# A change to a kernel

A Trainium2 kernel in raw Bass. Each change is traced through the code before it is run; then its result is given, and at the end why.

## The inputs

From the reference program:

~~~python
D_MODEL = 1024
BATCH = 1
SEQ = 256
DEPTH = 1
N_MEM = 256
ATTN_HEADS = 8
HEAD_DIM = 64
D_ATTN = ATTN_HEADS * HEAD_DIM
D_CONV = D_MODEL - D_ATTN
CONV_WIDTH = 31
Q_BLOCK = 128
MEM_HEADS = 4
MEM_HEAD_DIM = D_MODEL // MEM_HEADS
N_GROUPS = 4
EXPERTS_PER_GROUP = 8
N_EXPERTS = N_GROUPS * EXPERTS_PER_GROUP
TOP_K_IN_GROUP = 2
D_EXPERT = D_MODEL // 2
EPS = 1e-6
OFF_Q = 0
OFF_K = OFF_Q + D_ATTN
OFF_V = OFF_K + D_ATTN
OFF_F = OFF_V + D_ATTN
OFF_C = OFF_F + ATTN_HEADS
D_IN = OFF_C + 2 * D_CONV
DEPTH_2 = 2
N_A = DEPTH_2 // 2
N_B = DEPTH_2 - N_A
D_FF = 2816
LRU_WIDTH = D_MODEL
LRU_BLOCKS = 4
LRU_BW = LRU_WIDTH // LRU_BLOCKS
CONV_W = 4
LRU_C = 8.0
N_HEADS = 16
D_ATTN_2 = N_HEADS * HEAD_DIM
_drawn_inputs = setup_inputs
def setup_inputs(seed=0):
    out = dict(first_inputs(seed))
    for name, value in second_inputs(seed + 1).items():
        if name != "x":
            out[name + "_2"] = value
    return out
def setup_inputs(seed=0):
    import zlib
    import numpy as np
    out = dict(_drawn_inputs(seed))
    spreads = {}
    factors = {'b_glu': 2.73,
     'b_dw': 3.006,
     'conv_ln_b': 3.836,
     'norm_mem_g': 4.067,
     'mem_norm_g': 4.84,
     'b_route_group': 13.028,
     'b_route_expert': 8.0,
     'ffn1_norm_2': 8.0,
     'mix_norm_2': 4.137,
     'a_b_r_2': 8.0,
     'a_b_i_2': 8.0,
     'kv_norm_2': 13.921,
     'k_norm_2': 23.426,
     'q_norm_2': 22.182,
     'ffn2_norm_2': 8.0,
     'a_conv_b_2': 2.877}
    for name, (base, spread) in spreads.items():
        noise = np.random.default_rng([zlib.crc32(name.encode()), seed]).standard_normal(out[name].shape)
        drawn = base * np.exp(spread * noise) if base else spread * noise
        out[name] = __import__('jax').numpy.asarray(drawn.astype(out[name].dtype))
    for name, factor in factors.items():
        out[name] = (out[name] * factor).astype(out[name].dtype)
    return out
~~~

## The kernel

This version passes the check below. Parts that the changes do not touch are left out, as marked.

~~~python
from contextlib import ExitStack
import numpy as np
import concourse.bass as bass
from concourse import mybir
F32 = mybir.dt.float32
F32R = mybir.dt.float32r
I32 = mybir.dt.int32
ACT = mybir.ActivationFunctionType
ALU = mybir.AluOpType
AX = mybir.AxisListType
P = 128
T = 256
TT = T // P
D = 1024
DC = D // P
EPS = 1e-6
BIG = 1e30
HEADS, DH = 8, 64
DA = HEADS * DH
AC = DA // P
TAPS = 31
# ... lines 22 to 24 left out
E = GROUPS * PER
# ... lines 26 to 29 left out
NL = GROUPS + E
# ... lines 31 to 40 left out
UNITS = 3
# ... lines 42 to 49 left out
NCONST = columns(CONSTS, [
# ... lines 51 to 53 left out
NVEC = columns(VECTORS, [
    ("norm_mix", 8), ("b_glu", 8), ("w_dw", TAPS * 4), ("b_dw", 4), ("ln_g", 4), ("ln_b", 4),
# ... lines 56 to 96 left out
        self.n, self.bank, self.engine, self.emptied, self.before = n, bank, engine, emptied, before
class Plan:
    def __init__(self):
# ... lines 100 to 106 left out
        self.ufirst = {}
# ... lines 108 to 110 left out
        for i, engine in enumerate(engines):
# ... lines 112 to 124 left out
    def unit(self, stage, piece, kind, index, freed):
        self.ufirst.setdefault(stage, len(self.units))
# ... lines 127 to 145 left out
def make_plan():
# ... lines 147 to 153 left out
    p.add("memv", ["act"] * 4)
    p.add("wout", ["dve"] * 8)
# ... lines 156 to 183 left out
    at = p.stream_values("memv", at)
    at = p.stream("wout", at)
# ... lines 186 to 233 left out
def two_blocks(nc, xT, memT, consts, keys, vectors, w_forget, w_route, stream, ffn, w_gate, w_up, w_down, out):
    plan = make_plan()
    sources = {"stream": stream, "ffn": ffn, "gate": w_gate, "up": w_up, "down": w_down}
    with ExitStack() as ctx:
# ... lines 238 to 242 left out
        X = sb("X", [P, DC, T])
        B1 = sb("B1", [P, DC, T])
        B2 = sb("B2", [P, DC, T])
        B3 = sb("B3", [P, DC, T])
# ... lines 247 to 256 left out
        C = sb("C", [P, NCONST])
        V = sb("V", [P, NVEC])
        wf = sb("wf", [P, DC, HEADS])
        wr = sb("wr", [P, DC, NL])
# ... lines 261 to 296 left out
        disp = B3[:, 4, :].rearrange("p (t e s) -> p t e s", t=TT, e=2)
        comb = B3[:, 5, :].rearrange("p (t e s) -> p t e s", t=TT, e=2)
        back = B3[:, 6, :]
# ... lines 300 to 303 left out
        Y = B3[:, 0:4, :].rearrange("p a t -> p (a t)")
        htok = B1[:, :, :].rearrange("p a t -> p (a t)").rearrange("p (t d) -> p t d", t=TT)
        ps = ctx.enter_context(nc.psum_tensor("ps", [P, 8, 512], F32))
        def bank(b):
            return ps[:, b, :]
        def const(name):
            at, n = CONSTS[name]
            return C[:, at:at + n]
        def vec(name, i=0):
            at, _ = VECTORS[name]
            return V[:, at + i:at + i + 1]
# ... lines 315 to 318 left out
        inputs_loaded = [sem(f"input{i}_loaded") for i in range(7)]
# ... lines 320 to 367 left out
        headroot = sem("headroot")
        head_ready = sem("head_ready")
        z_done = sem("z_done")
        z_ready = sem("z_ready")
        sigmoids = sem("sigmoids")
        products = sem("products")
        w_ready = sem("w_ready")
        w_turned = sem("w_turned")
        w_copied = sem("w_copied")
        so_done = sem("so_done")
        router_exp = sem("router_exp")
        router_in = sem("router_in")
        chosen_ready = sem("chosen_ready")
        maxrank_in = sem("maxrank_in")
        npass_ready = sem("npass_ready")
        stored = sem("stored")
        class Moe:
            def __init__(self, tag):
                self.disp_ready = sem(f"{tag}disp_ready")
                self.gathered = sem(f"{tag}gathered")
                self.xg_ready = sem(f"{tag}xg_ready")
                self.comb_turned = sem(f"{tag}comb_turned")
                self.back_ready = sem(f"{tag}back_ready")
                self.hidden_done = sem(f"{tag}hidden_done")
                self.esilu_ready = sem(f"{tag}esilu_ready")
                self.eprod_ready = sem(f"{tag}eprod_ready")
                self.hidden_turned = sem(f"{tag}hidden_turned")
                self.ehid_ready = sem(f"{tag}ehid_ready")
                self.y_done = sem(f"{tag}y_done")
                self.y_ready = sem(f"{tag}y_ready")
                self.spread_done = sem(f"{tag}spread_done")
                self.spread_taken = sem(f"{tag}spread_taken")
        hot, cold = Moe("main_"), Moe("more_")
        cold_loaded = sem("more_loaded")
        shifted = sem("ranks_shifted")
        by_name = {"tile_done": tile_done, "hidden_done": hot.hidden_done, "y_done": hot.y_done,
                   "down_done": down_done, "gu_done": gu_done, "lo_ready": lo_ready, "unit_read": unit_read}
        block = ctx.enter_context(nc.Block())
        def slot_of(stage, j):
            n = plan.first[stage] + j
            return n % SLOTS
        def wait_piece(eng, stage, j):
            n = plan.first[stage] + j
            eng.wait_ge(loaded[n % SLOTS], plan.pieces[n][4])
        def piece(stage, j, k):
            return ring[:, slot_of(stage, j), :].rearrange("p (k n) -> p k n", k=k)
        def wait_taken(eng, tile):
            eng.wait_ge(taken[tile.engine], tile.emptied)
        def unit_views(u):
            n, kind, index, _ = plan.units[u]
            w = ring[:, n % SLOTS, :]
            hi, lo = Wh[:, u % UNITS, :], Wl[:, u % UNITS, :]
            if kind == "columns":
                shape = lambda a: a.rearrange("p (k n) -> p k n", k=DC)
                return shape(w)[:, :, index * P:(index + 1) * P], shape(hi), shape(lo)
            return w[:, index * UNIT:(index + 1) * UNIT], hi, lo
        def moe_slots(n0=0):
            return [(plan.first["moe"] + j) % SLOTS for j in range(SLOTS)]
        S_G0, S_G1, S_U0, S_U1, S_D0, S_D1 = moe_slots()
        MOE_BASE = {(plan.first["moe"] + j) % SLOTS: plan.pieces[plan.first["moe"] + j][4] - 16 for j in range(SLOTS)}
        @block.sync
        def _(sp):
            def load(n):
                source, index, floats, _, _ = plan.pieces[n]
                if n >= SLOTS:
# ... lines 433 to 438 stand in the diff
            with sp.Fori(1, PAIRS) as n:
                for j, (source, e) in enumerate(MOE_ORDER):
                    s = (plan.first["moe"] + j) % SLOTS
                    if j < 4:
                        sp.wait_ge(hot.hidden_done, 2 * n - 1 + j // 2)
                    else:
                        sp.wait_ge(hot.y_done, 2 * n)
                    sp.dma_start(ring[:, s, :], source[2 * n + e]).then_inc(loaded[s], 16)
            sp.wait_ge(npass_ready, 1)
            passes = sp.value_load(npass[0:1, 0:1], min_val=1, max_val=4)
            with sp.If(passes > 1):
                sp.wait_ge(hot.y_done, E)
                with sp.Fori(1, passes) as q:
                    with sp.Fori(0, PAIRS) as n:
                        sp.wait_ge(cold.y_done, (q - 1) * E + 2 * n + 1)
                        for j, (source, e) in enumerate(MOE_ORDER):
                            s = (plan.first["moe"] + j) % SLOTS
                            sp.dma_start(ring[:, s, :], source[2 * n + e]).then_inc(cold_loaded, 16)
                sp.wait_ge(chosen_ready, 2)
            start = plan.first["ffn0"]
            def ffn_loads(which):
                base = plan.first[f"ffn{which}"]
                head = SLOTS + (FC - SLOTS) % SLOTS
                for j in range(head):
                    load(base + j)
                with sp.Fori(0, (FC - head) // SLOTS) as i:
                    for j in range(SLOTS):
                        n = base + head + j
                        sp.wait_ge(lo_ready, 3 * SLOTS * i + plan.pieces[n - SLOTS][3][1])
                        sp.dma_start(ring[:, n % SLOTS, 0:FPIECE], ffn[6 * i + FC * which + head + j]).then_inc(loaded[n % SLOTS], 16)
            n = start
            for which in range(4):
                while n < plan.first[f"ffn{which}"]:
                    load(n)
                    n += 1
                ffn_loads(which)
                n += FC
            last = plan.stage["ffn3"]
            for b in range(4):
                wait_taken(sp, last[b])
                sp.dma_start(out[:, 2 * b * T:(2 * b + 2) * T], X[:, 2 * b:2 * b + 2, :].rearrange("p c t -> p (c t)")).then_inc(stored, 16)
            sp.wait_ge(stored, 4 * 16)
        @block.gpsimd
        def _(pool):
            pool.memset(zin[:, :, 0:PAD], 0.0).then_inc(prepared, 1)
            pool.memset(rank[:, :, :], -1.0).then_inc(prepared, 1)
            pool.memset(gates[:, :, :], 0.0).then_inc(prepared, 1)
            pool.wait_ge(inputs_loaded[0], 16)
            for n in range(len(NORMS)):
                pool.wait_ge(ms_ready, n + 1)
                if n:
                    pool.wait_ge(diag_ready, TT * n)
                pool.tensor_tensor(rs[:, :], ms[:, :], const("neghalf"), ALU.pow).then_inc(rs_ready, 1)
        @block.scalar
        def _(act):
            steps = [0]
            act.nop().then_inc(hot.y_ready, 1)
            act.nop().then_inc(hot.back_ready, 1)
            def step(ins):
# ... lines 498 to 507 stand in the diff
                plus = (lambda v, k: v) if i is None else (lambda v, k: k * i + v)
                n = plan.units[u][0]
                if wait_load:
                    act.wait_ge(loaded[n % SLOTS], plus(plan.pieces[n][4], load_step))
                if u >= UNITS:
                    name, value = plan.units[u - UNITS][3]
                    act.wait_ge(by_name[name], plus(value, freed_step))
                w, hi, _ = unit_views(u)
                act.activation(hi, w, ACT.Copy).then_inc(hi_ready, 1)
            def split_upto(limit):
                while ucursor[0] < min(limit, len(plan.units)):
                    split_unit(ucursor[0])
                    ucursor[0] += 1
            def high(name, src, ready, chunks=range(DC)):
                for c in chunks:
                    ready(c)
                    act.activation(Hh[:, c, :], src(c), ACT.Copy).then_inc(hh_ready, 1)
            def when_normed(name):
                return lambda c: act.wait_ge(normed, NORM[name][2] + c + 1)
            def chunk(buf):
                return lambda c: buf[:, c, :]
            def squares(name, src, ready, dst=H):
                n, chunks, base = NORM[name]
                if n:
                    act.wait_ge(msum_done, n)
                for c in range(chunks):
                    ready(c)
                    act.activation(dst[:, c, :], src(c), ACT.Square).then_inc(square_done, 1)
            def take(stage, i, dst, func=ACT.Copy, scale=1.0, bias=None, cols=T, rows=P):
                t = plan.stage[stage][i]
                act.wait_ge(tile_done, t.n + 1)
                extra = {} if bias is None else {"bias": bias}
                act.activation(dst, bank(t.bank)[0:rows, 0:cols], func, scale=scale, **extra).then_inc(taken["act"], 1)
            squares("mix", chunk(X), lambda c: act.wait_ge(inputs_loaded[2], 16))
            high("mix", chunk(H), when_normed("mix"))
            split_upto(UNITS)
            act.wait_ge(inputs_loaded[1], 16)
            act.wait_ge(taken["dve"], plan.stage["forget"][0].emptied)
            step(act.activation(small[0:HEADS, 1, :], small[0:HEADS, 0, :], ACT.Abs))
            step(act.activation(small[0:HEADS, 1, :], small[0:HEADS, 1, :], ACT.Exp, scale=-1.0))
            act.activation(small[0:HEADS, 2, :], small[0:HEADS, 1, :], ACT.Ln, bias=1.0).then_inc(forget_exp, 1)
            at = VECTORS["lam"][0]
            step(act.activation(spl[:, 0, :], V[:, at:at + DC], ACT.Abs))
            step(act.activation(spl[:, 0, :], spl[:, 0, :], ACT.Exp, scale=-1.0))
            act.activation(spl[:, 1, :], spl[:, 0, :], ACT.Ln, bias=1.0).then_inc(lam_ready, 1)
            u0 = plan.ufirst["glu"]
            for c in range(AC):
                t = plan.stage["glu"][2 * c]
                act.wait_ge(tile_done, t.n + 1)
                act.activation(zin[:, 4 + c, PAD:PAD + T], bank(t.bank)[:, 0:T], ACT.Sigmoid, bias=vec("b_glu", 4 + c)).then_inc(taken["act"], 1)
                split_upto(u0 + 2 * c + 2 + UNITS)
            squares("mem", chunk(B3), lambda c: act.wait_ge(inputs_loaded[3], 16), dst=B1)
            def take_all(stage, dst, **more):
                for m in range(len(plan.stage[stage])):
                    take(stage, m, dst(m), **more)
                    split_upto(plan.ufirst[stage] + m + 1 + UNITS)
            def take_values(stage, dst):
                u0 = plan.ufirst[stage]
                for m in range(len(plan.stage[stage])):
                    if m % TT == 0:
                        split_upto(u0 + 2 * m + 3 + UNITS)
                    take(stage, m, dst(m), cols=512)
# ... lines 570 to 573 left out
            high("mem", chunk(B3), when_normed("mem"))
            split_upto(plan.ufirst["memk"] + UNITS)
            memv = B2[:, :, :].rearrange("p c t -> p (c t)").rearrange("p (t d) -> p t d", t=TT)
            take_all("memk", lambda m: B1[:, m, :])
            act.wait_ge(hl_ready, SPLIT["mem"] + DC)
            act.dma_start(B3[:, 4:8, :].rearrange("p c t -> p (c t)"), keys).then_inc(inputs_loaded[6], 16)
            def mem_dst(m):
                return memv[:, m % 2, (m // 2) * 512:(m // 2 + 1) * 512]
            take_values("memv", mem_dst)
            split_upto(plan.ufirst["wout"] + UNITS)
            def softmax_exp(g, src, widths):
# ... lines 585 to 588 left out
                for t, w in enumerate(widths):
                    act.activation(prob(g)[:, at:at + w], src[:, at:at + w], ACT.Exp, bias=negmax[:, g % 2, t:t + 1],
# ... lines 591 to 595 left out
            for s in range(HEADS + 3):
# ... lines 597 to 600 left out
                if s >= 4 and s % 2 == 0:
                    j = (s - 4) // 2
                    act.wait_ge(o_done, j + 1)
                    act.activation(B3[:, j, :], bank(7)[:, 0:T], ACT.Copy).then_inc(o_copied, 1)
            squares("attn", lambda c: B3[:, c, :], lambda c: act.wait_ge(o_copied, c + 1))
            high("mixed", chunk(B5), when_normed("attn"), range(AC))
            squares("conv", lambda c: B5[:, 4 + c, :], lambda c: act.wait_ge(centred, c + 1), dst=B3[:, 4:8, :])
# ... lines 608 to 613 left out
            def squares_behind(name, stage, cap=None):
                u0 = plan.ufirst[stage]
                cap = cap or len(plan.units)
                def ready(c):
                    if c:
                        split_upto(min(cap, u0 + c + UNITS))
                    residual(stage)(c)
                squares(name, chunk(X), ready)
                split_upto(min(cap, u0 + DC + UNITS))
            squares_behind("memq", "wout")
# ... lines 624 to 634 left out
            squares_behind("moe", "mo", plan.ufirst["ffn0"])
# ... lines 636 to 678 left out
            squares("final", lambda c: X[:, c, :], after_moe)
            def swiglu(which):
                u0, base = plan.ufirst[f"ffn{which}"], FC * which
# ... lines 682 to 705 left out
                split_upto(u0 + 3 * FC + 2)
            def squares_ffn(name, which):
                squares(name, chunk(X), residual_ffn(which))
                split_upto(plan.ufirst[f"ffn{which}"] + 3 * FC + UNITS)
            def residual_ffn(which):
                return lambda c: wait_taken(act, plan.stage[f"ffn{which}"][c // 2])
            squares("ffn0", chunk(X), when_normed("final"))
            split_upto(plan.ufirst["ffn0"] + UNITS)
# ... lines 714 to 718 left out
            for m in range(8):
                take("r", m, B3[:, m, :], func=ACT.Sigmoid, bias=vec("b_r", m))
# ... lines 721 to 724 left out
            for m in range(8):
                act.activation(B5[:, m, :], B3[:, m, :], ACT.Tanh, scale=spl[:, 3, m:m + 1]).then_inc(decay_ready, 1)
            for m in range(8):
                act.wait_ge(decay_ready, m + 1)
                act.activation(B3[:, m, :], B3[:, m, :], ACT.Exp, scale=spl[:, 3, m:m + 1]).then_inc(decay_ready, 1)
            split_upto(plan.ufirst["gate"] + 1 + UNITS)
# ... lines 731 to 740 left out
            def head_norm(stage, dst, base):
                def root(m):
                    act.wait_ge(headsum_done, base + m + 1)
                    if base + m >= 2:
                        act.wait_ge(head_ready, base + m - 1)
                    act.activation(work[:, 2 + m % 2, 0:T], bank(4 + m % 2)[:, 0:T], ACT.Sqrt, scale=1.0 / DH,
                                   bias=const("eps")).then_inc(headroot, 1)
                for m in range(8):
                    t = plan.stage[stage][m]
                    act.wait_ge(tile_done, t.n + 1)
                    act.activation(dst[:, m, :], bank(t.bank)[:, 0:T], ACT.Copy).then_inc(headsq, 1)
# ... lines 752 to 754 left out
                    split_upto(plan.ufirst[stage] + m + 1 + UNITS)
# ... lines 756 to 762 left out
            split_upto(plan.ufirst["ffn2"] + UNITS)
# ... lines 764 to 766 left out
            head_norm("bq", B3, 8)
# ... lines 768 to 786 left out
        def _(pe):
# ... lines 788 to 822 left out
            def project(stage, name=None, after=None):
                u0, tiles = plan.ufirst[stage], plan.stage[stage]
# ... lines 825 to 836 left out
            def values(stage):
                u0, tiles = plan.ufirst[stage], plan.stage[stage]
# ... lines 839 to 858 left out
            pe.wait_ge(inputs_loaded[0], 16)
            norm("mix", H)
            t = plan.stage["forget"][0]
            pe.wait_ge(inputs_loaded[4], 16)
            for c in range(DC):
                pe.wait_ge(normed, NORM["mix"][2] + c + 1)
                last = pe.matmul(bank(t.bank)[0:HEADS, 0:T], wf[:, c, :], H[:, c, :], start=(c == 0), stop=(c == DC - 1))
# ... lines 866 to 872 left out
            values("memv")
            v1 = B5[:, 0:4, :].rearrange("p c t -> p (c t)").rearrange("p (t d) -> p t d", t=TT)
            memv = B2[:, :, :].rearrange("p c t -> p (c t)").rearrange("p (t d) -> p t d", t=TT)
            keyside = B3[:, 4:8, :]
# ... lines 877 to 913 left out
            for c in range(AC):
                pe.wait_ge(conv_step, 4 * (TAPS - 1) + c + 1)
                last = pe.matmul(bank(5)[:, 0:T], ones, B5[:, 4 + c, :], start=(c == 0), stop=(c == AC - 1))
            last.then_inc(mean_done, 1)
            norm("conv", B3[:, 4:8, :])
            project("wout", "mixed")
# ... lines 920 to 922 left out
            for s in range(MH + 2):
# ... lines 924 to 941 left out
                if s >= 2:
# ... lines 943 to 946 left out
                    for c in range(2):
                        for kt in range(TT):
                            f0 = (2 * (s - 2) + c) * P
                            last = pe.matmul(bank(7)[:, c * T:(c + 1) * T], memv[:, kt, f0:f0 + P],
# ... lines 951 to 962 left out
            pe.wait_ge(inputs_loaded[5], 16)
            for tt in range(TT):
                for c in range(DC):
                    last = pe.matmul(bank(t.bank)[:, tt * NL:(tt + 1) * NL], H[:, c, tt * P:(tt + 1) * P], wr[:, c, :],
# ... lines 967 to 1063 left out
            def swiglu(which):
                u0, tiles, name = plan.ufirst[f"ffn{which}"], plan.stage[f"ffn{which}"], f"ffn{which}"
# ... lines 1066 to 1082 left out
                            by_low(bank(4 + g)[:, 0:T], unit_at(g, j), name if g == 0 else None).then_inc(gu_done, 1)
                def down_of(j, i=None, first=False, final=False):
                    u = unit_at(2, j)
                    wait_split(u, i)
                    hidden_value = FC * which + j + 1
                    pe.wait_ge(hidl_ready, hidden_value if i is None else 6 * i + hidden_value)
                    hi, lo = Wh[:, u % UNITS, :], Wl[:, u % UNITS, :]
                    for m in range(DC):
                        if first and m % 2 == 0:
                            open_tile(tiles[m // 2])
                        o, w = bank(m // 2)[:, (m % 2) * T:(m % 2 + 1) * T], slice(m * P, (m + 1) * P)
                        pe.matmul(o, hi[:, w], hidh[:, j % 2, :], start=(first and m % 2 == 0), stop=False, skip_group_check=True)
                        pe.matmul(o, lo[:, w], hidh[:, j % 2, :], start=False, stop=False, skip_group_check=True)
                        last = pe.matmul(o, hi[:, w], hidl[:, j % 2, :], start=False, stop=final, skip_group_check=True)
                        if final and m % 2:
                            last.then_inc(tile_done, 1)
                    if not final:
                        last.then_inc(down_done, 1)
                gate_up(0)
                gate_up(1)
                down_of(0, first=True)
                with pe.Fori(0, 3) as i:
                    for j in range(2, 8):
                        gate_up(j, i)
                        down_of(j - 1, i)
                for j in range(20, FC):
                    gate_up(j)
                    down_of(j - 1)
                down_of(FC - 1, final=True)
            norm("ffn0", H)
            swiglu(0)
            norm("lru", H)
            project("rec", "lru")
            wait_piece(pe, "r", 0)
            w = ring[:, slot_of("r", 0), :].rearrange("p (g n k m) -> p g n k m", g=2, n=NB, k=2)
            for g, stage in enumerate(["r", "i"]):
                for m, t in enumerate(plan.stage[stage]):
                    open_tile(t)
                    for k in range(2):
                        pe.wait_ge(xconv_ready, 2 * (m // 2) + k + 1)
                        last = pe.matmul(bank(t.bank)[:, 0:T], w[:, g, m // 2, k, (m % 2) * P:(m % 2 + 1) * P], B1[:, 2 * (m // 2) + k, :],
                                         start=(k == 0), stop=(k == 1))
                    last.then_inc(tile_done, 1)
            project("gate")
            project("aout", "aout")
            norm("ffn1", H)
            swiglu(1)
            norm("kv", H)
            def headsum(stage, base, m):
                pe.wait_ge(taken["act"], plan.stage[stage][m].emptied)
                if base + m >= 2:
                    pe.wait_ge(headroot, base + m - 1)
                pe.matmul(bank(4 + m % 2)[:, 0:T], const("headsum"), work[:, m % 2, 0:T], start=True, stop=True).then_inc(headsum_done, 1)
            def project_heads(stage, base, name):
                def after(m):
                    if m:
                        headsum(stage, base, m - 1)
                project(stage, name, after)
                headsum(stage, base, 7)
            project_heads("kvk", 0, "kv")
            values("kvv")
# ... lines 1144 to 1153 stand in the diff
                    pe.matmul(bank(4 + s % 2)[:, P:3 * P], B3[r0:r0 + DH, c, P:T], B1[r0:r0 + DH, c, :], start=True, stop=True).then_inc(z_done, 1)
                if 2 <= s < SH + 2:
                    h = s - 2
                    pe.wait_ge(w_ready, 2 * h + 2)
                    if h:
                        pe.wait_ge(w_copied, h)
                    turn(weight(h), w_turned)
                if s >= 3:
                    h = s - 3
                    pe.wait_ge(w_copied, h + 1)
                    if h % 2 == 0 and h:
                        pe.wait_ge(hl_ready, SPLIT["sticko"] + h // 2)
                    last = weigh(h, memv, turned_prob(h % 2))
                    if h % 2:
                        last.then_inc(so_done, 1)
            project("bo", "sticko")
            norm("ffn3", H)
            swiglu(3)
        @block.vector
        def _(dve):
            steps = [0]
            def step(ins):
                ins.then_inc(vstep, 1)
                steps[0] += 1
                dve.wait_ge(vstep, steps[0])
            ucursor = [0]
            def split_unit(u, i=None):
                dve.wait_ge(hi_ready, u + 1 if i is None else 18 * i + u + 1)
                w, hi, lo = unit_views(u)
                dve.tensor_tensor(lo, w, hi.bitcast(F32), ALU.subtract).then_inc(lo_ready, 1)
            def split_upto(limit, between=None):
                while ucursor[0] < min(limit, len(plan.units)):
                    split_unit(ucursor[0])
                    ucursor[0] += 1
                    if between:
                        between()
            lows = [0]
            def low(name, src, chunks=range(DC)):
                lows[0] = SPLIT[name] + chunks[-1] + 1
                for c in chunks:
                    dve.wait_ge(hh_ready, SPLIT[name] + c + 1)
                    dve.tensor_tensor(Hl[:, c, :], src(c), Hh[:, c, :].bitcast(F32), ALU.subtract).then_inc(hl_ready, 1)
            def norm(name, src, dst, gain, width=D):
                n, chunks, base = NORM[name]
                dve.wait_ge(msum_done, n + 1)
                if n:
                    dve.wait_ge(rs_ready, n)
                dve.tensor_scalar(ms[:, :], bank(6)[:, 0:TT], 1.0 / width, EPS, ALU.mult, ALU.add).then_inc(ms_ready, 1)
                dve.wait_ge(rs_ready, n + 1)
                if n:
                    dve.wait_ge(rbcast_done, n)
                for t in range(TT):
                    dve.tensor_scalar(diag[:, t * P:(t + 1) * P], ident, rs[:, t:t + 1], None, ALU.mult).then_inc(diag_ready, 1)
                dve.wait_ge(rbcast_done, n + 1)
                if lows[0]:
                    dve.wait_ge(hl_ready, lows[0])
                for c in range(chunks):
                    dve.scalar_tensor_tensor(out=dst(c), in0=src(c), scalar=gain(c), in1=bank(7)[:, 0:T],
                                             op0=ALU.mult, op1=ALU.mult).then_inc(normed, 1)
            def chunk(buf, first=0):
                return lambda c: buf[:, first + c, :]
            def gain(name):
                return lambda c: vec(name, c)
            def add_tile(stage, m):
                t = plan.stage[stage][m]
                dve.wait_ge(tile_done, t.n + 1)
                dve.tensor_tensor(X[:, m, :], bank(t.bank)[:, 0:T], X[:, m, :], ALU.add).then_inc(taken["dve"], 1)
            def add_all(stage, cap=None):
                cap = cap or len(plan.units)
                for m in range(8):
                    add_tile(stage, m)
                    split_upto(min(cap, plan.ufirst[stage] + m + UNITS))
            dve.wait_ge(inputs_loaded[0], 16)
            dve.wait_ge(inputs_loaded[1], 16)
            dve.wait_ge(inputs_loaded[2], 16)
            norm("mix", chunk(X), chunk(H), gain("norm_mix"))
            low("mix", chunk(H))
            split_upto(UNITS)
            t = plan.stage["forget"][0]
            dve.wait_ge(tile_done, t.n + 1)
            dve.wait_ge(hl_ready, SPLIT["mix"] + DC)
            dve.tensor_scalar(small[0:HEADS, 0, :], bank(t.bank)[0:HEADS, 0:T], vec("b_forget")[0:HEADS, :], None, ALU.add).then_inc(taken["dve"], 1)
            dve.wait_ge(forget_exp, 1)
            step(dve.scalar_tensor_tensor(out=small[0:HEADS, 3, :], in0=small[0:HEADS, 0, :], scalar=0.0, in1=small[0:HEADS, 2, :],
                                          op0=ALU.min, op1=ALU.subtract))
            queryside = const("queryside")
            step(dve.tensor_tensor_scan(queryside[0:HEADS, :], const("scan1")[0:HEADS, :], small[0:HEADS, 3, :], 0.0, ALU.mult, ALU.add))
            step(dve.tensor_copy(queryside[DH:DH + HEADS, :], queryside[0:HEADS, :]))
            at = VECTORS["lam"][0]
            dve.wait_ge(lam_ready, 1)
            step(dve.tensor_scalar(spl[:, 2, :], V[:, at:at + DC], -1.0, 0.0, ALU.mult, ALU.max))
            step(dve.tensor_tensor(spl[:, 2, :], spl[:, 2, :], spl[:, 1, :], ALU.add))
            dve.tensor_scalar(spl[:, 3, :], spl[:, 2, :], -8.0, None, ALU.mult).then_inc(lam_ready, 1)
            step(dve.tensor_scalar(qg[:, :], vec("q_gain"), DH ** -0.5, None, ALU.mult))
            dve.wait_ge(prepared, 1)
            for c in range(AC):
                split_upto(plan.ufirst["glu"] + 2 * c + 1 + UNITS)
                dve.wait_ge(taken["act"], plan.stage["glu"][2 * c].emptied)
                t = plan.stage["glu"][2 * c + 1]
                dve.wait_ge(tile_done, t.n + 1)
                dve.scalar_tensor_tensor(out=zin[:, c, PAD:PAD + T], in0=bank(t.bank)[:, 0:T], scalar=vec("b_glu", c), in1=zin[:, 4 + c, PAD:PAD + T],
                                         op0=ALU.add, op1=ALU.mult).then_inc(taken["dve"], 1)
            split_upto(plan.ufirst["glu"] + 8 + UNITS)
            dve.wait_ge(taken["dve"], plan.stage["glu"][7].emptied)
            conv = [0]
            def convolve(steps):
                for _ in range(steps):
                    k, c = conv[0] // AC, conv[0] % AC
                    if k == TAPS:
                        return
                    conv[0] += 1
                    z = zin[:, c, PAD - TAPS + 1 + k:PAD - TAPS + 1 + k + T]
                    if k == 0:
                        ins = dve.tensor_scalar(B5[:, 4 + c, :], z, vec("w_dw", 4 * k + c), vec("b_dw", c), ALU.mult, ALU.add)
                    else:
                        dve.wait_ge(conv_step, 4 * k + c - 3)
                        ins = dve.scalar_tensor_tensor(out=B5[:, 4 + c, :], in0=z, scalar=vec("w_dw", 4 * k + c), in1=B5[:, 4 + c, :],
                                                       op0=ALU.mult, op1=ALU.add)
                    ins.then_inc(conv_step, 1)
            dve.wait_ge(inputs_loaded[3], 16)
# ... lines 1274 to 1281 stand in the diff
            for a in range(2):
                for j in range(4):
# ... lines 1284 to 1289 stand in the diff
                at = 0
                for t, w in enumerate(widths):
                    dve.tensor_scalar(prob(g)[:, at:at + w], prob(g)[:, at:at + w], rowinv[:, g % 2, t:t + 1], None, ALU.mult).then_inc(prob_ready, 1)
                    at += w
            for s in range(HEADS + 1):
                if s < HEADS:
                    dve.wait_ge(score_done, s + 1)
                    if s >= 3:
                        dve.wait_ge(turned, s - 2)
                    dve.tensor_tensor(prob(s), bank(4 + s % 2)[:, 0:3 * P], const("causal"), ALU.add).then_inc(score_read, 1)
                    dve.wait_ge(score_read, s + 1)
                    step(dve.tensor_reduce(negmax[:, s % 2, 0:1], prob(s)[:, 0:P], AX.X, ALU.max, negate=True))
# ... lines 1302 to 1307 stand in the diff
                dve.scalar_tensor_tensor(out=B5[:, 4 + c, :], in0=bank(5)[:, 0:T], scalar=-1.0 / DA, in1=B5[:, 4 + c, :],
                                         op0=ALU.mult, op1=ALU.add).then_inc(centred, 1)
            low("mixed", chunk(B5), range(AC))
            norm("conv", chunk(B5, 4), chunk(B5, 4), gain("ln_g"), width=DA)
            low("mixed", chunk(B5), range(AC, DC))
            add_all("wout")
            norm("memq", chunk(X), chunk(H), gain("norm_mem"))
            low("memq", chunk(H))
            split_upto(plan.ufirst["mo"] + UNITS)
            def low_heads(j):
                dve.wait_ge(hh_ready, SPLIT["memo"] + 2 * j + 2)
                c = slice(2 * j, 2 * j + 2)
                dve.tensor_tensor(Hl[:, c, :].rearrange("p c t -> p (c t)"), bank(7),
                                  Hh[:, c, :].rearrange("p c t -> p (c t)").bitcast(F32), ALU.subtract).then_inc(hl_ready, 2)
            for s in range(MH + 1):
                g = HEADS + s
                if s < MH:
                    dve.wait_ge(score_done, g + 1)
                    dve.tensor_reduce(negmax[:, g % 2, :], bank(4 + g % 2).rearrange("p (t k) -> p t k", t=TT), AX.X, ALU.max,
                                      negate=True).then_inc(max_ready, 1)
                if s >= 1:
                    softmax_scale(g - 1, [T, T])
                if s >= 2:
                    low_heads(s - 2)
            low_heads(MH - 1)
            add_all("mo", plan.ufirst["ffn0"])
            norm("moe", chunk(X), chunk(H), gain("norm_ffn"))
            t = plan.stage["route"][0]
            dve.wait_ge(tile_done, t.n + 1)
            at = VECTORS["b_route"][0]
            dve.tensor_tensor(lg[:, :, :], bank(t.bank)[:, 0:TT * NL].rearrange("p (t n) -> p t n", t=TT),
                              V[:, at:at + NL].unsqueeze(1).to_broadcast([P, TT, NL]), ALU.add).then_inc(taken["dve"], 1)
            dve.wait_ge(taken["dve"], t.emptied)
            def over(ap, n):
                return ap.unsqueeze(2).to_broadcast([P, TT, n])
            def first(name, n):
                return const(name).unsqueeze(1).to_broadcast([P, TT, n])
            def top1(dist, n, name, score, best, onehot):
                step(dve.tensor_scalar(score, dist, 0.0, None, ALU.is_ge))
                step(dve.tensor_tensor(score, score, first(name, n), ALU.mult))
                step(dve.tensor_reduce(best, score, AX.X, ALU.max))
                step(dve.tensor_tensor(onehot, score, over(best, n), ALU.is_equal))
            step(dve.tensor_reduce(r1[:, 0, :], lg[:, :, 0:GROUPS], AX.X, ALU.max))
            dve.tensor_tensor(r4[:, 0, :, :], lg[:, :, 0:GROUPS], over(r1[:, 0, :], GROUPS), ALU.subtract).then_inc(router_in, 1)
            dve.wait_ge(router_in, 1)
            gsel = r4[:, 3, :, :]
            top1(r4[:, 0, :, :], GROUPS, "first4", r4[:, 2, :, :], r1[:, 1, :], gsel)
            step(dve.tensor_tensor(pick32[:, :, :, :].rearrange("p t j g -> p t g j"),
                                   lg[:, :, GROUPS:NL].rearrange("p t (g j) -> p t g j", g=GROUPS),
                                   gsel.unsqueeze(3).to_broadcast([P, TT, GROUPS, PER]), ALU.mult))
            step(dve.tensor_reduce(r8[:, 0, :, :], pick32[:, :, :, :], AX.X, ALU.add))
            step(dve.tensor_reduce(r1[:, 3, :], r8[:, 0, :, :], AX.X, ALU.max))
            step(dve.tensor_tensor(r8[:, 1, :, :], r8[:, 0, :, :], over(r1[:, 3, :], PER), ALU.subtract))
            oh1, oh2 = r8[:, 3, :, :], r8[:, 6, :, :]
            top1(r8[:, 1, :, :], PER, "first8", r8[:, 2, :, :], r1[:, 4, :], oh1)
            step(dve.scalar_tensor_tensor(out=r8[:, 4, :, :], in0=oh1, scalar=-BIG, in1=r8[:, 1, :, :], op0=ALU.mult, op1=ALU.add))
            dve.tensor_reduce(r1[:, 5, :], r8[:, 4, :, :], AX.X, ALU.max).then_inc(router_in, 1)
            dve.wait_ge(router_in, 2)
            step(dve.tensor_tensor(r8[:, 5, :, :], r8[:, 4, :, :], over(r1[:, 5, :], PER), ALU.subtract))
            top1(r8[:, 5, :, :], PER, "first8", r8[:, 2, :, :], r1[:, 4, :], oh2)
            step(dve.tensor_tensor(r8[:, 7, :, :], oh1, oh2, ALU.add))
# ... lines 1369 to 1372 left out
            step(dve.tensor_reduce(r1[:, 2, :], r4[:, 1, :, :], AX.X, ALU.add))
# ... lines 1374 to 1391 left out
            dve.tensor_reduce(mr[:, 0:1], rank[:, :, :].rearrange("p t e -> p (t e)"), AX.X, ALU.max).then_inc(maxrank_in, 1)
            t = plan.stage["maxrank"][0]
            dve.wait_ge(tile_done, t.n + 1)
            dve.tensor_reduce(mrow[0:1, 0:1], bank(t.bank)[0:1, 0:P], AX.X, ALU.max).then_inc(taken["dve"], 1)
            dve.wait_ge(taken["dve"], t.emptied)
            step(dve.tensor_scalar(mrow[0:1, 4:8], const("passes")[0:1, :], mrow[0:1, 0:1], None, ALU.is_le))
            step(dve.tensor_reduce(mrow[0:1, 1:2], mrow[0:1, 4:8], AX.X, ALU.add))
# ... lines 1399 to 1411 left out
            def collect(S, k):
                for r in range(4):
                    dve.wait_ge(S.spread_done, 4 * k + r + 1)
                    xs = X[:, 2 * r:2 * r + 2, :].rearrange("p c t -> p (c t)")
# ... lines 1416 to 1452 left out
            norm("final", chunk(X), chunk(X), gain("final"))
            def swiglu(which):
                u0, base = plan.ufirst[f"ffn{which}"], FC * which
# ... lines 1456 to 1480 left out
                split_upto(u0 + 3 * FC + 2)
                for b, t in enumerate(plan.stage[f"ffn{which}"]):
                    dve.wait_ge(tile_done, t.n + 1)
                    xs = X[:, 2 * b:2 * b + 2, :].rearrange("p c t -> p (c t)")
                    dve.scalar_tensor_tensor(out=xs, in0=bank(b), scalar=0.5, in1=xs, op0=ALU.mult, op1=ALU.add).then_inc(taken["dve"], 1)
            norm("ffn0", chunk(X), chunk(H), gain("ffn1_0"))
            split_upto(plan.ufirst["ffn0"] + UNITS)
            low("ffn0", chunk(H))
            swiglu(0)
            norm("lru", chunk(X), chunk(H), gain("mix_0"))
            low("lru", chunk(H))
            split_upto(plan.ufirst["rec"] + UNITS)
            for m in range(8):
# ... lines 1494 to 1505 left out
                split_upto(plan.ufirst["rec"] + m + 1 + UNITS)
# ... lines 1507 to 1510 left out
            for m in range(8):
# ... lines 1512 to 1515 left out
                step(dve.tensor_tensor(square, B3[:, m, :], B3[:, m, :], ALU.mult))
                dve.scalar_tensor_tensor(out=B5[:, m, :], in0=square, scalar=1.0, in1=B5[:, m, :],
                                         op0=ALU.add, op1=ALU.mult).then_inc(ssq_ready, 1)
            u0 = plan.ufirst["gate"]
            split_upto(u0 + 1 + UNITS)
            for m in range(8):
                dve.wait_ge(root_ready, m + 1)
                step(dve.tensor_tensor(B4[:, m, :], B4[:, m, :], B5[:, m, :], ALU.mult))
                step(dve.tensor_tensor_scan(B5[:, m, :], B3[:, m, :], B4[:, m, :], 0.0, ALU.mult, ALU.add))
                split_upto(u0 + m + 1 + UNITS)
# ... lines 1526 to 1529 left out
            norm("ffn1", chunk(X), chunk(H), gain("ffn2_0"))
            low("ffn1", chunk(H))
            split_upto(plan.ufirst["ffn1"] + UNITS)
            swiglu(1)
            norm("kv", chunk(X), chunk(H), gain("kv"))
            low("kv", chunk(H))
            split_upto(plan.ufirst["kvk"] + UNITS)
            dve.wait_ge(hl_ready, SPLIT["kv"] + DC)
            for c in range(DC):
                dve.scalar_tensor_tensor(out=H[:, c, :], in0=X[:, c, :], scalar=vec("ffn1_1", c), in1=bank(7)[:, 0:T],
                                         op0=ALU.mult, op1=ALU.mult).then_inc(renormed, 1)
            def head_norm(stage, dst, base, g):
                for m in range(8):
                    split_upto(plan.ufirst[stage] + m + 1 + UNITS)
                    dve.wait_ge(headroot, base + m + 1)
# ... lines 1545 to 1547 left out
                    dve.scalar_tensor_tensor(out=dst[:, m, :], in0=dst[:, m, :], scalar=g, in1=r, op0=ALU.mult, op1=ALU.mult).then_inc(head_ready, 1)
            head_norm("kvk", B1, 0, vec("k_gain"))
            split_upto(plan.ufirst["ffn2"] + UNITS - 1)
            low("ffn2", chunk(H))
            split_upto(plan.ufirst["ffn2"] + UNITS)
            swiglu(2)
            norm("stick", chunk(X), chunk(H), gain("mix_1"))
            low("stick", chunk(H))
            split_upto(plan.ufirst["bq"] + UNITS)
            head_norm("bq", B3, 8, qg[:, 0:1])
# ... lines 1558 to 1587 left out
            norm("ffn3", chunk(X), chunk(H), gain("ffn2_1"))
            low("ffn3", chunk(H))
            split_upto(plan.ufirst["ffn3"] + UNITS)
# ... lines 1591 to 1598 left out
def _vectors(i):
# ... lines 1600 to 1603 left out
    parts = {
        "norm_mix": _columns(i["norm_mix_g"][0]), "b_glu": _columns(i["b_glu"][0]),
        "w_dw": i["w_dw"][0].reshape(TAPS * AC, P).T, "b_dw": _columns(i["b_dw"][0]),
# ... lines 1607 to 1621 left out
def _layouts(i):
# ... lines 1623 to 1638 left out
    w_route = np.concatenate([i["w_route_group"][0], i["w_route_expert"][0].transpose(1, 0, 2).reshape(D, E)], 1)
# ... lines 1640 to 1642 left out
    return {
        "xT": _chunks(i["x"][0].T), "memT": _chunks(i["mem"][0].T), "consts": constants()[0], "keys": constants()[1], "vectors": _vectors(i),
        "w_forget": _chunks(w_in[:, f:c]), "w_route": _chunks(w_route), "stream": np.stack(stream), "ffn": np.concatenate(ffn, 0),
# ... lines 1646 to 1657 left out
~~~

## The check

Each version is built for the chip and then run in the instruction-level simulator with its race detector on. The run must end, and the outputs must be finite and agree with the reference within bounds. A version can fail by a data race, a semaphore race, a deadlock, NaN or inf, wrong values, a read of memory that it has not written, or a refusal by the build. The simulator fills memory that was never written with NaN and refuses most reads of bytes that still belong to an earlier tile.

## Change 1, to the kernel above

~~~diff
--- before.py
+++ after.py
@@ -433,6 +433,9 @@
                     name, value = plan.pieces[n - SLOTS][3]
                     sp.wait_ge(by_name[name], value)
                 sp.dma_start(ring[:, n % SLOTS, 0:floats], sources[source][index]).then_inc(loaded[n % SLOTS], 16)
+            for i, dst, src in [(2, X[:, :, :].rearrange("p c t -> p (c t)"), xT), (0, C[:, :], consts), (1, V[:, :], vectors),
+                                (4, wf[:, :, :].rearrange("p c h -> p (c h)"), w_forget)]:
+                sp.dma_start(dst, src).then_inc(inputs_loaded[i], 16)
             for n in range(plan.first["moe"] + SLOTS):
                 load(n)
             MOE_ORDER = [(w_gate, 0), (w_gate, 1), (w_up, 0), (w_up, 1), (w_down, 0), (w_down, 1)]
@@ -498,10 +501,9 @@
                 ins.then_inc(astep, 1)
                 steps[0] += 1
                 act.wait_ge(astep, steps[0])
-            for i, (dst, src) in [(2, (X[:, :, :].rearrange("p c t -> p (c t)"), xT)), (0, (C[:, :], consts)),
-                                  (1, (V[:, :], vectors)), (4, (wf[:, :, :].rearrange("p c h -> p (c h)"), w_forget)),
-                                  (3, (B3[:, :, :].rearrange("p c t -> p (c t)"), memT)),
-                                  (5, (wr[:, :, :].rearrange("p c h -> p (c h)"), w_route))]:
+            act.wait_ge(inputs_loaded[2], 16)
+            for i, dst, src in [(3, B3[:, :, :].rearrange("p c t -> p (c t)"), memT),
+                                (5, wr[:, :, :].rearrange("p c h -> p (c h)"), w_route)]:
                 act.dma_start(dst, src).then_inc(inputs_loaded[i], 16)
             ucursor = [0]
             def split_unit(u, wait_load=True, i=None, unit_step=0, freed_step=0, load_step=0):
@@ -1144,10 +1146,10 @@
             swiglu(2)
             norm("stick", H)
             project_heads("bq", 8, "stick")
-            pe.wait_ge(head_ready, 16)
             for s in range(SH + 3):
                 if s < SH:
                     c, r0 = s // 2, (s % 2) * DH
+                    pe.wait_ge(head_ready, DC + c + 1)
                     if s >= 2:
                         pe.wait_ge(z_ready, s - 1)
                     pe.matmul(bank(4 + s % 2)[:, 0:P], B3[r0:r0 + DH, c, 0:P], B1[r0:r0 + DH, c, 0:P], start=True, stop=True)
@@ -1274,8 +1276,7 @@
             norm("mem", chunk(B3), chunk(B3), gain("mem_norm"))
             split_upto(plan.ufirst["memk"] + UNITS - 1, lambda: convolve(5))
             low("mem", chunk(B3))
-            split_upto(plan.ufirst["wout"] + UNITS, lambda: convolve(5))
-            convolve(4 * TAPS)
+            split_upto(plan.ufirst["memv"] + UNITS, lambda: convolve(4))
             keyside = B3[:, 4:8, :]
             pick = const("pick").rearrange("p (a j) -> p a j", a=2)
             dve.wait_ge(inputs_loaded[6], 16)
@@ -1284,6 +1285,7 @@
                     r0 = a * DH + 32
                     last = dve.tensor_scalar(keyside[r0:r0 + HEADS, j, :], queryside[0:HEADS, :], pick[0:HEADS, a, j:j + 1], None, ALU.mult)
                     last.then_inc(bias_ready, 1)
+            split_upto(plan.ufirst["wout"] + UNITS, lambda: convolve(4))
             def softmax_scale(g, widths):
                 dve.wait_ge(exp_done, TT * (g + 1))
                 step(dve.reciprocal(rowinv[:, g % 2, :], rowsum[:, g % 2, :]))
@@ -1302,6 +1304,8 @@
                     dve.tensor_reduce(negmax[:, s % 2, 1:2], prob(s)[:, P:3 * P], AX.X, ALU.max, negate=True).then_inc(max_ready, 1)
                 if s >= 1:
                     softmax_scale(s - 1, [P, T])
+                    convolve(2)
+            convolve(4 * TAPS)
             norm("attn", chunk(B3), chunk(B5), gain("attn_g"), width=DA)
             dve.wait_ge(mean_done, 1)
             for c in range(AC):
~~~

### Trace

1. The diff hunk by hunk.
 - Hunk 1, sync: four DMAs (X, C, V, wf) are issued ahead of the ring loads and raise `inputs_loaded[2]`, `[0]`, `[1]`, `[4]`.
 - Hunk 2, scalar: those four DMAs leave this queue. A wait on `inputs_loaded[2]` now precedes the DMAs into B3 (`[3]`) and wr (`[5]`).
 - Hunk 3, tensor: `pe.wait_ge(head_ready, 16)` becomes `pe.wait_ge(head_ready, DC + c + 1)` inside the s loop. This touches B3, B1 and banks 4 and 5.
 - Hunk 4, vector: the splits stop at memv + UNITS with `convolve(4)` between them, and the full convolution is removed from that point.
 - Hunk 5, vector: the remaining wout splits follow the keyside writes.
 - Hunk 6, vector: `convolve(2)` after each `softmax_scale`, and `convolve(4 * TAPS)` before `norm("attn")`.

2. Hunks 1 and 2: does each input semaphore still receive exactly 16? Indices 2, 0, 1 and 4 come once from `sp`, and 3 and 5 once from `act`. Index 6 is still raised once, by the keys DMA. Every semaphore has a single DMA, so 16 means that all its data landed.
 - The readers are `squares("mix")` with `[2]`, PE `norm("mix")` with `[0]`, the forget matmul with `[4]`, and the DVE with `[0]`, `[1]`, `[2]`. All name the same indices as before.
 - Does the new ACT wait form a cycle? The X DMA is the first thing that `sp` issues and it waits for nothing, so no cycle arises.
 - The ring DMAs write `ring` only, while the moved ones write X, C, V and wf. The destinations do not overlap.

3. Hunk 4: can the DVE block at `dve.wait_ge(inputs_loaded[6], 16)` with something ahead of the keys DMA that needs it? ACT issues that DMA after `take_all("memk", ...)` and after `act.wait_ge(hl_ready, SPLIT["mem"] + DC)`.
 - The last trip of `take_all`, m = 7, splits to `ufirst["memk"] + 8 + 3`. PE needs low parts of the memk units only, up to 8 past `ufirst["memk"]`. If memv follows memk, the DVE has delivered low parts up to `ufirst["memv"] + 3` by then.
 - `low("mem")` precedes this on the DVE, so `hl_ready` is reached. ACT's own release waits name `tile_done` or `unit_read` values of units three back, which the DVE has already passed. The plan lines for the unit order are left out, but nothing printed closes a cycle.
 - After the keyside writes the DVE resumes splitting to wout + 3, and `values("memv")` gets the rest of its low parts then.

4. Hunks 4 to 6: does the convolution keep its count and order? `conv[0]` persists across calls. Step (k, c) waits for `4 * k + c - 3`, which is exactly the count after step (k-1, c).
 - k=1, c=0 waits for 1, k=15, c=2 waits for 59, and k=30, c=3 waits for 120. Each is the number of steps up to and including the needed predecessor.
 - The final `convolve(4 * TAPS)` runs out at 124 and returns. PE waits for 121 to 124 before it reads B5[:, 4:8].
 - zin is only read, and B5 4:8 lies outside v1, which is B5 0:4. The accesses added among the softmax steps therefore do not touch prob, rowinv or the keyside.
 - Does PE's mean matmul into bank 5 still come after the DVE's read of the last score there? The last score (s = 7) is read ahead of `convolve(4 * TAPS)` on the DVE, unless the small calls had already finished all 124 steps, as the passing code had. The score consumer chain through prob and `turned` precedes it on PE in either case.
 - Does the late convolution starve PE? In the loop, PE's attention work waits on softmax, not on `conv_step`. `norm("attn")` follows the convolution on the DVE. PE's mean waits depend only on the convolution, so there is no cycle.

5. Hunk 3, first the operands. For `bq` the DVE raises `head_ready` once per chunk on writing `dst[:, m, :]` with base 8, after the 8 increments from kvk. Chunk c of B3 is thus final at 8 + c + 1 = `DC + c + 1`. s = 0 and 1 wait for 9, s = 6 and 7 (c = 3) for 12, and s = 14 and 15 for 16. B1 was complete at 8. The SBUF reads are covered.

6. Hunk 3, then the banks: what else did the wait for 16 order? The z matmuls write `bank(4 + s % 2)`. The head norm uses the same banks: `headsum` writes `bank(4 + m % 2)[:, 0:T]`, and ACT's `root(m)` reads it into `work` and raises `headroot`.
 - In the old code the DVE's head step m waited for `headroot, base + m + 1`. `head_ready` of 16 therefore implied `headroot` of 16, with all reads of banks 4 and 5 finished.
 - PE just before the loop runs `headsum("bq", 8, 7)`. It waits for `headroot >= 8 + 7 - 1 = 14`, so roots m = 0 to 5 are done. It writes bank 5 and raises `headsum_done` to 16.
 - s = 0 then waits for `head_ready >= 9`, which gives `headroot >= 9`, weaker than the 14 already held. It writes bank 4. Root m = 6 reads bank 4 and is `headroot` 15, which PE has not waited for.
 - s = 1 has c = 0 and also waits for 9. The `z_ready` wait begins at s = 2. It writes bank 5 with start=True. Root m = 7 reads bank 5 and is `headroot` 16. That root cannot start until `headsum_done` reaches 16, and also waits for `head_ready >= 14`.

7. Could the unprinted ACT lines order this? Lines 752 to 754 are left out, so `taken["act"]` of bq tile 7 might cover root 6. It cannot cover root 7: `headsum(7)` itself waits for that `taken["act"]`, and root 7 waits for the `headsum_done` that `headsum(7)` raises. PE's s = 1 write comes after `headsum(7)` with only `head_ready >= 9` in between. The PE body from `project_heads` to the matmul is fully printed.
 - Head step m = 0 of bq meets 9 without any knowledge of root 7. The ACT read of bank 5 and the PE write of bank 5 are unordered. The Trainium skill's PSUM page says that two different engines on one bank and quadrant at once is a collision error, and that the hardware does not arbitrate.
 - On a plausible schedule PE passes at once, since `head_ready` has usually passed 9 by the last headsum, while ACT's root 7 still waits for `head_ready >= 14`. The overwrite may then come before the read and spoil the mean square as well.

8. Weighing. Input loading, split order and convolution close on their counts. The loosened `head_ready` wait covers the B3 chunk but drops the protection of banks 4 and 5 against ACT's last square-root reads. The break is certain in the ordering for s = 1 and root 7, and likely for s = 0 and root 6. Wrong values could follow, but the race detector should report the unordered PSUM accesses first. The forecast is a data race on bank 4 or 5 at the start of the stick attention loop.

Verdict before the run: it fails with a data race (chance of passing: 5 in 100).

### Result

The version failed with a data race.

~~~text
PsumBankConflict: PSUM bank conflict (core 0): PE WRITE(ps) and the earlier Activation READ(ps) both use PSUM bank 4, partitions 0-31, and nothing orders them: the earlier instruction is Activation instruction #935 and engine PE is only synchronized with Activation instructions through #933.
Prior Instruction I-2327 : ACT Activation wait:S[head_ready]>=13 out=[dt.float32@work_set+1024:[[2048, 128], [1, 256]]] in=[dt.float32@ps_set+2048:[[4096, 128], [1, 256]], dt.float32@C_set+1490:[[2267, 128], [1, 1]], 0.015625, 0] func=ActivationFunctionType.Sqrt  update:S[headroot]++1
Current Instruction I-8941 :  PE Matmult wait:S[head_ready]>=9 out=[dt.float32@ps_set+2048:[[4096, 128], [1, 128]]] in=[dt.float32@B1_set:[[2048, 64], [1, 128]], dt.float32@B3_set:[[2048, 64], [1, 128]]] start_tensor_calc=True stop_tensor_calc=True tile_size=(64, 128) tile_position=(0, 0) 
~~~

## Trying a fix

Steps 6 to 8 found this fault. The message's I-2327 is root m = 6 of bq, reading bank 4 (`head_ready` >= 13); PE's I-8941 is the s = 0 write, waiting for 9. The repair must supply `headroot` 16, which also covers root m = 7 on bank 5.

~~~diff
--- before.py
+++ after.py
@@ -1147,4 +1147,5 @@
             norm("stick", H)
             project_heads("bq", 8, "stick")
+            pe.wait_ge(headroot, 16)
             for s in range(SH + 3):
                 if s < SH:
~~~

`headroot` reaches 16 only after root 7, so both banks are read before s = 0 writes. Root 7 needs `head_ready` 14 and `headsum_done` 16, both reached without the loop, so no deadlock follows. The per-chunk waits stay. The remaining risk is a left-out Activation line that reuses `work` or another buffer while the vector engine finishes head steps 6 and 7, an order that the old wait for 16 may have carried. Chance of passing: 66 in 100.

The patched version passed the check.

The run confirms that `headroot` 16 orders the reads of both banks, though the patched version was not run on a chip. It cures the fault with slightly more order than needed: s = 0 writes bank 4 and needs 15, so its overlap with root 7 is given up. The wait implies `head_ready` 14, so the per-chunk waits for c = 0 to 5 cannot hold PE back. The forecast's risk in `work` was a guess at left-out lines; no report bears it out.

## Why change 1 failed

What protected these lines before was a chain: `pe.wait_ge(head_ready, 16)` held PE until the DVE's last head step, which itself waits for `headroot` 16.

The rule comes from the message and from the Trainium skill's page on PSUM: two engines on one bank and quadrant at once raise `PSUM_COLLISION`, unarbitrated. On a chip, accesses that overlap can raise that error and return wrong data to the reader, and a read that comes after the write would take scores as sums of squares.

The trace in hindsight. The forecast was right, and steps 6 and 7 decided it. The message names the pair for s = 0, root 6, which step 8 called only "likely"; it settles step 7's doubt, since the left-out ACT lines did not cover root 6. The s = 1, root 7 pair is not in the message, but the printed lines show it, and the patched version closes it.

Step 2's list "The readers are" omits `act.wait_ge(inputs_loaded[1], 16)`, ACT's wait on `[3]` in `squares("mem")`, Pool's on `[0]`, PE's on `[5]` and DVE's on `[3]` and `[6]`; the conclusion stands. Step 3 is loose in saying that the DVE has already passed ACT's release values: a `tile_done` value is raised by PE, so it rests on PE finishing its memk tiles, for which the DVE delivers the low parts before it stops at `[6]`. Step 4's claims about `turned` and PE's waits rest on left-out PE lines, and step 3's on the unit order; the patched version keeps both changes, and no run tested either alone. Step 7's "usually passed 9" is too weak: `headroot` 14 includes root 5, which waits for `head_ready >= 8 + 5 - 1 = 12`, so in the failing version the waits for 9 at s = 0 and 1 are always met already and hold nothing back.

To carry over. When a wait for a whole count is split into per-chunk waits, list every buffer and PSUM bank that the old count protected through other engines' waits, and check that the first accesses to each reused buffer or bank still follow the last conflicting ones. In PSUM any access by another engine to the same bank and quadrant conflicts, even in other columns.
